# A change to a kernel

A Trainium2 kernel in raw Bass. Each change is traced through the code before it is run; then its result is given, and at the end why.

## The inputs

From the reference program:

~~~python
D_MODEL = 1024
BATCH = 1
SEQ = 1024
DEPTH = 1
LRU_WIDTH = 5 * D_MODEL // 4
LRU_BLOCKS = 16
LRU_BLOCK = LRU_WIDTH // LRU_BLOCKS
CONV_WIDTH = 4
LRU_C = 8.0
RW_HEAD = 64
RW_WIDTH = D_MODEL
RW_HEADS = RW_WIDTH // RW_HEAD
RW_DECAY_LORA = 64
RW_AAA_LORA = 64
RW_MV_LORA = 32
RW_GATE_LORA = 160
RW_LN_EPS = 64e-5
ATT_HEAD = 64
ATT_HEADS = D_MODEL // ATT_HEAD
ATT_KV_HEADS = ATT_HEADS // 4
ATT_GROUP = ATT_HEADS // ATT_KV_HEADS
ATT_WIDTH = ATT_HEADS * ATT_HEAD
KV_WIDTH = ATT_KV_HEADS * ATT_HEAD
WINDOW = 128
BLOCK = 128
D_FF = -(-8 * D_MODEL // (3 * 256)) * 256
N_BRANCH = 3
RMS_EPS = 1e-6
QK_EPS = 1e-6
NEG_INF = -1e30
RW_SIZES = (RW_WIDTH, RW_WIDTH, RW_WIDTH, RW_DECAY_LORA, RW_AAA_LORA, RW_GATE_LORA)
RW_COLS = sum(RW_SIZES)
RW_POINTS = tuple(int(v) for v in np.cumsum(RW_SIZES)[:-1])
IN_SIZES = (LRU_WIDTH, LRU_WIDTH, RW_COLS, ATT_WIDTH, KV_WIDTH, KV_WIDTH, N_BRANCH * D_MODEL)
IN_COLS = sum(IN_SIZES)
~~~

The reference program's inputs, by name, type and shape:

~~~text
x: float32 [1, 1024, 1024]
c: float32 [1, 1024]
w_ada: float32 [1, 1024, 6144]
b_ada: float32 [1, 6144]
w_in: float32 [1, 1024, 10528]
conv_w: float32 [1, 4, 1280]
conv_b: float32 [1, 1280]
lru_wa: float32 [1, 16, 80, 80]
lru_ba: float32 [1, 1280]
lru_wx: float32 [1, 16, 80, 80]
lru_bx: float32 [1, 1280]
lru_lambda: float32 [1, 1280]
w_lru_o: float32 [1, 1280, 1024]
rw_mu: float32 [1, 3360]
rw_w0: float32 [1, 1024]
rw_w2: float32 [1, 64, 1024]
rw_a0: float32 [1, 1024]
rw_a2: float32 [1, 64, 1024]
rw_g2: float32 [1, 160, 1024]
rw_kk: float32 [1, 1024]
rw_ka: float32 [1, 1024]
rw_rk: float32 [1, 1024]
rw_ln_w: float32 [1, 1024]
rw_ln_b: float32 [1, 1024]
rw_v0: float32 [0, 1024]
rw_v1: float32 [0, 1024, 32]
rw_v2: float32 [0, 32, 1024]
w_rw_o: float32 [1, 1024, 1024]
q_gain: float32 [1, 64]
k_gain: float32 [1, 64]
sinks: float32 [1, 16]
w_att_o: float32 [1, 1024, 1024]
w_out: float32 [1, 1024, 1024]
w_ffn_in: float32 [1, 1024, 5632]
w_ffn_out: float32 [1, 2816, 1024]
~~~

## The kernel

This version passes the check below. Parts that the changes do not touch are left out, as marked.

~~~python
import math
from contextlib import ExitStack
import numpy as np
import concourse.bass as bass
from concourse import mybir
F32 = mybir.dt.float32
F32R = mybir.dt.float32r
I32 = mybir.dt.int32
ALU = mybir.AluOpType
ACT = mybir.ActivationFunctionType
AX = mybir.AxisListType
P = 128
T = 1024
# ... lines 14 to 17 left out
LRU_G = 5
# ... lines 19 to 23 left out
CHUNK = 64
CHUNKS = T // CHUNK
LEVELS = int(math.log2(CHUNK))
# ... lines 27 to 41 left out
C_ID, C_BD, C_ONE, C_ATT, C_AM, C_E2, C_RST, C_LV = 0, 128, 256, 384, 896, 1024, 1088, 2112
C_N = C_LV + 2 * LEVELS * CHUNK
# ... lines 44 to 71 left out
        at = C_LV + 2 * lv * CHUNK
# ... lines 73 to 89 left out
        at = BASE[name] + c
        self.slot = at % 2
        self.before = i * PER[name] + at
        self.loads = i * (PER[name] // 2) + at // 2 - STREAM_START // 2
def build(nc, a, out):
    ctx = ExitStack()
    with ctx:
        def sb(name, shape, dt=F32):
            return ctx.enter_context(nc.sbuf_tensor(name, shape, dt))
        def sem(name):
            return ctx.enter_context(nc.semaphore(name))
        def dram(name, rows):
            return nc.dram_tensor(name, (rows, T), F32, kind="Internal").ap()
        y_a, y_b, y_c, gates = dram("y_a", LRU_W), dram("y_b", RW_W), dram("y_c", D), dram("gates_sig", 3 * D)
        x_hi = sb("x_hi", [P, KT, T], F32R)
        x_lo = sb("x_lo", [P, KT, T], F32R)
# ... lines 106 to 119 stand in the diff
        headsum = keep[:, C_BD:C_BD + P]
        ones = keep[:, C_ONE:C_ONE + P]
        def carve(sizes):
            at, got = 0, {}
            for name, n in sizes:
                got[name] = arena[:, at:at + n]
                at += n
            assert at <= ARENA, at
            return got
# ... lines 129 to 142 left out
        def made_by(engine, *names):
            got = [sem(n) for n in names]
            engine_sems[engine] += got
            return got if len(got) > 1 else got[0]
# ... lines 147 to 160 left out
        def wait_alone(eng):
            eng.sem_inc(passed[eng.engine.name], 1)
        def upto(n):
            return max(n, 0) + 1 if isinstance(n, int) else n + 1
# ... lines 165 to 167 left out
        def load_block(sp, blk, src, width):
            n = src.shape[1] * width
            dst = w_raw[:, blk.slot, 0:n].rearrange("p (k m) -> p k m", m=width)
            sp.wait_ge(s_wsplit, upto(blk.before - 1))
            wait_alone(sp)
            sp.dma_start(dst, src).then_inc(s_w[blk.slot], 16)
        def split_block(pool, blk, n):
# ... lines 175 to 180 left out
            nc.gpsimd.tensor_tensor(lo, raw, hi.bitcast(F32), ALU.subtract).then_inc(s_wsplit, 1)
        def three_passes(dst, w, x, first, last):
            (wh, wl), (xh, xl) = w, x
            n = len(dst)
            for m, (wp, xp) in enumerate(((wh, xh), (wh, xl), (wl, xh))):
                for h in range(n):
                    ins = nc.tensor.matmul(dst[h], wp, xp[h], start=first and m == 0, stop=last and m == 2)
            return ins
        def dense(pe, blk, width=P, tiles=KT, first=0, ready=None, after=None, used=None):
            pe.wait_ge(s_wsplit, upto(blk.before + 1))
            dst = [ps[0:width, 2 * blk.slot + h, :] for h in range(2)]
# ... lines 192 to 221 left out
        def load_parameters(act):
            for src, dst in (("rw_w0", PR_W0), ("rw_a0", PR_A0), ("rw_kk", PR_KK), ("rw_ka", PR_KA), ("rw_rk", PR_RK),
                             ("rw_ln_w", PR_LNW), ("rw_ln_b", PR_LNB)):
                act.dma_start(row_rw[dst:dst + 8, :], a[src][0].rearrange("(t p) -> t p", p=P)).then_inc(s_par, 16)
# ... lines 226 to 229 left out
            for src, dst in (("conv_b", LP_CB), ("lru_ba", LP_BA), ("lru_bx", LP_BX), ("lru_lambda", LP_LAM)):
                act.dma_start(row_lru[dst:dst + LRU_T, :], a[src][0].rearrange("(t p) -> t p", p=P)).then_inc(s_par, 16)
            act.dma_start(sinks_b, a["sinks"].broadcast_to([P, 16])).then_inc(s_par, 16)
        gain_sem = sem("gains_loaded")
        def load_gains(sp):
            for col, name in ((0, "q_gain"), (1, "k_gain")):
# ... lines 236 to 243 stand in the diff
        al, rt = rw["ar"][:, 0:T], rw["ar"][:, T:2 * T]
        chunked = lambda ap: ap.rearrange("p (c n) -> p c n", c=CHUNKS)
        ar = rw["ar"].rearrange("p (s c n) -> p c s n", s=2, c=CHUNKS)
        scratch = arena[:, rw_at["t1"]:rw_at["t1"] + 4 * T]
        tk = scratch.rearrange("p (c q n) -> p c q n", c=CHUNKS, q=4)
        TK_V, TK_B, TK_K, TK_A = range(4)
        am = rw["am"].rearrange("p (c q n) -> p c q n", c=CHUNKS, q=4)
        AM_BA, AM_BR, AM_KA, AM_KR = range(4)
# ... lines 252 to 254 left out
        HEADS = (slice(0, 64), slice(64, 128))
        def batch(B):
            return slice(B * BATCH, (B + 1) * BATCH)
        def blocks_of(ap, lv, odd):
# ... lines 259 to 269 stand in the diff
        (r_tk, r_am, r_x0, r_y1, r_xu, r_ak, r_w, r_qmg, r_s, r_y) = made_by(
            "pe", "tokens_major_done", "pair_products_done", "level0_product_done", "level_product_done", "level_update_done", "ak_v_done",
            "solve_done", "q_m_and_g_done", "state_done", "y_batch_done")
        (a_xp, a_sa, a_sqk, a_gate, a_g, a_exp, a_f, a_wa) = made_by(
            "act", "rw_stream_copied", "rw_sigmoids_ready", "rw_kk_squared", "gate_ready", "rw_g_ready",
            "rw_exponentials", "rw_state_scale", "rw_lora_in_ready")
# ... lines 276 to 282 stand in the diff
        lr = carve([("xp", T + 8), ("xa", LRU_G * T), ("ga", T), ("gx", T), ("aa", T), ("a2", T), ("gy", T), ("ya", T),
                    ("gw", LRU_G * 4 * P), ("ada", 2 * 1024), ("acc", 1024), ("halo", 2 * T)])
        LRU_ARENA = 14 * T + 8 + 20 * P + 2048 + 1024
        halo = lr["halo"].rearrange("p (s n) -> p s n", s=2)
        HALO_DONE = (1, 3, 5, 7, 8)
        l_halo = made_by("act", "lru_halo_ready")
# ... lines 289 to 298 left out
        l_ev, l_sa, l_rt, l_exp = made_by("act", "lru_block_evacuated", "lru_gates_ready", "lru_root_ready", "lru_decay_ready")
        l_pe, l_ada = made_by("pe", "lru_gates_done", "ada_sums_taken")
# ... lines 301 to 394 left out
        def _(sp):
# ... lines 396 to 401 left out
            for part, (n0, n1) in enumerate(ADA_PARTS):
                for n in range(n0, n1):
# ... lines 404 to 406 left out
                    sp.dma_start(ada_w0[:, n % ADA_SLOTS, :], src).then_inc(s_ada[part], 16)
# ... lines 408 to 410 left out
            sp.dma_start(rw["am"][:, 0:C_N - C_AM], a["consts"][:, C_AM:C_N]).then_inc(s_mask, 16)
            w2, a2, g2 = a["rw_w2"][0], a["rw_a2"][0], a["rw_g2"][0]
            with sp.Fori(0, PAIRS) as i:
                for c in range(3):
                    load_block(sp, Block("rwkv", c, i), cols(w_in, COL_RW + c * RW_W + i * P, P), P)
                sp.wait_ge(r_g, upto(i))
                wait_alone(sp)
# ... lines 418 to 424 stand in the diff
                for nm, q in (("lru_wa", 0), ("lru_wx", 1)):
                    for b, side, r0, r1, br, o0, o1, bo in PIECES_OF[j]:
                        src = a[nm][0, bass.ds(g * 8 + b, 1), br:br + r1 - r0, bo:bo + o1 - o0].rearrange("o n m -> (o n) m")
                        sp.dma_start(gw[r0:r1, j, q, abs(side), o0:o1], src).then_inc(s_gw[j], 16)
            with sp.Fori(0, TURNS["lru"]) as g:
                for c, (kind, j) in enumerate(LRU_ORDER):
# ... lines 431 to 447 left out
            for gg in range(GROUPS):
                b = Block("att", 3 * gg)
                dst = w_raw[:, b.slot, :].rearrange("p (k s m) -> p k s m", k=KT, s=2)
                sp.wait_ge(s_wsplit, upto(b.before - 1))
                for s in range(2):
                    src = cols(w_in, COL_K + 256 * s + HEAD * gg, HEAD)
                    sp.dma_start(dst[:, :, s, :], src).then_inc(s_w[b.slot] if s else s_kfirst, 16)
# ... lines 455 to 494 left out
            def load_down(blk, turn, part):
                rows = wo[bass.ds(turn * (2 * P), 2 * P), part * 512:(part + 1) * 512].rearrange("(k p) m -> p k m", p=P)
# ... lines 497 to 499 left out
            with sp.Fori(0, TURNS["ffn"]) as i:
                for part in range(2):
                    sp.wait_ge(m_ss, upto(3 + part))
# ... lines 503 to 505 left out
                for part in range(2):
                    load_down(Block("ffn", 4 + part, i), i, part)
            for part in range(2):
                load_up(Block("ffn_last", part), 2 * TURNS["ffn"] + 1, part)
            for part in range(2):
                load_down(Block("ffn_last", 2 + part), TURNS["ffn"], part)
# ... lines 512 to 516 left out
        def _(pool):
            seed(pool, "pool")
            def split_turns(name, sizes):
                with pool.Fori(0, TURNS[name]) as i:
                    for c, n in enumerate(sizes):
                        split_block(pool, Block(name, c, i), n)
            for c, n in enumerate((1024, 1024, 256)):
                split_block(pool, Block("lora", c), n)
# ... lines 525 to 532 stand in the diff
            split_turns("lru", [1024] * (2 * LRU_G))
            for c in range(PER["att"]):
                if c % 3 == 0:
                    pool.wait_ge(s_kfirst, (c // 3 + 1) * 16)
# ... lines 537 to 547 left out
        def _(pe):
            mm = nc.tensor.matmul
# ... lines 550 to 575 left out
            for k in range(KT):
# ... lines 577 to 580 left out
                for blk in lora:
                    w = [t[:, blk.slot, k * P:(k + 1) * P] for t in (w_hi, w_lo)]
                    x = [[t[:, k, h * 512:(h + 1) * 512] for h in range(2)] for t in (x_hi, x_lo)]
                    ins = three_passes([ps[:, 2 * blk.slot + h, :] for h in range(2)], w, x, k == 0, k == KT - 1)
# ... lines 585 to 587 left out
            dense(pe, Block("lora", 2), width=32)
            pe.wait_ge(a_xp, upto(2))
            def sums(dst_bank, lhs, x):
                for h in range(2):
                    ins = mm(ps[:, dst_bank + h, :], lhs, x[:, h * 512:(h + 1) * 512], start=True, stop=True)
# ... lines 593 to 600 stand in the diff
                    mm(ps[:, 4 + h, :], rw["lw"][0:64, :], rw["wa"][0:64, hs], start=True, stop=True)
                    ins = mm(ps[:, 6 + h, :], rw["lw"][64:128, :], rw["wa"][64:128, hs], start=True, stop=True)
                ins.then_inc(r_lwa, 1)
                pe.wait_ge(a_gate, upto(i * 3))
# ... lines 605 to 607 left out
                def key_squares(k):
# ... lines 609 to 612 left out
                    if k < 4:
                        for c in range(CHUNKS // 4 * k, CHUNKS // 4 * (k + 1)):
                            for hp in HEADS:
                                ins = mm(ps[hp, 4, c:c + 1], rw["bv"][hp, c * CHUNK:(c + 1) * CHUNK], ones[hp, 0:1], start=True, stop=True)
                        if k == 3:
                            ins.then_inc(r_kks, 1)
# ... lines 619 to 626 stand in the diff
                dense(pe, Block("rwkv", 3, i), after=key_squares)
                pe.wait_ge(a_xp, upto(XP0 + i * 3 + 3))
                dense(pe, Block("rwkv", 4, i))
                pe.wait_ge(v_kn, upto(i * 2 + 1))
# ... lines 631 to 635 left out
                each = [[(c, h, hp) for c in range(B * BATCH, (B + 1) * BATCH) for h, hp in enumerate(HEADS)] for B in range(2)]
                for B in range(2):
# ... lines 638 to 640 left out
                    for j in range(4 * B, 4 * B + 4):
                        tok = slice(j * P, (j + 1) * P)
                        for q, src in enumerate((rw["v"], rw["bn"], rw["kt"], al)):
                            ins = pe.transpose(ps[:, j, q * P:(q + 1) * P], src[:, tok], ident)
                    ins.then_inc(r_tk, 1)
                for quarter in range(4):
# ... lines 647 to 649 left out
                    for c in range(4 * quarter, 4 * quarter + 4):
                        for src, at in ((rw["bn"], 0), (rw["kt"], 2 * CHUNK)):
                            for hp in HEADS:
                                dst = ps[hp, c // 2, c % 2 * 256 + at:c % 2 * 256 + at + 2 * CHUNK]
# ... lines 654 to 691 left out
                for B in range(2):
                    pe.wait_ge(v_xu, upto(xu_count(i, LEVELS - 1, B, 1)))
# ... lines 694 to 750 left out
            def lru_gates(g, j):
# ... lines 752 to 758 left out
                rows = slice(0 if j + 1 < LRU_G else 64, P if j > 0 else 64)
                for q in range(2):
                    for h in range(2):
                        hs = slice(h * 512, (h + 1) * 512)
# ... lines 763 to 980 left out
            def down(name, c0, i, turn):
                pe.wait_ge(m_hl, upto(turn * 2 + 2))
                for m in range(8):
# ... lines 984 to 990 left out
                    dst = [ps[:, 4 + 2 * (m % 2) + h, :] for h in range(2)]
# ... lines 992 to 1036 left out
        def _(act):
# ... lines 1038 to 1055 left out
            for t in range(8):
                fn(xs[:, t, :], xs[:, t, :], ACT.Copy, scale=rstd[:, t:t + 1]).then_inc(p0_act, 1)
            act.wait_ge(lam_s, upto(2))
            fn(rate2, rate, ACT.Exp, scale=-1.0).then_inc(p0_act, 1)
            for k in range(KT):
                act.wait_ge(h_tmp, upto(k + 1))
                fn(x_hi[:, k, :], h_tmpb[:, k % 2, :], ACT.Copy).then_inc(h_hi, 1)
            xp = rw["xp"]
            def copy_stream(blk, count, mixed, width=P):
                act.wait_ge(s_dense, upto(blk.before + 1))
                act.wait_ge(v_mix, upto(mixed))
                fn(halves(xp[0:width, 1:T + 1]), ps[0:width, 2 * blk.slot:2 * blk.slot + 2, :], ACT.Copy).then_inc(a_xp, 1)
            act.wait_ge(h_lo, upto(KT))
            for c, width in enumerate((P, P, 32)):
                copy_stream(Block("lora", c), c, 2 * c, width)
# ... lines 1071 to 1079 stand in the diff
                    copy_stream(Block("rwkv", s, i), None, XM0 + i * 6 + 2 * s)
                def gate(c):
                    blk = Block("rwkv", 3 + c, i)
                    act.wait_ge(s_dense, upto(blk.before + 1))
                    act.wait_ge(s_gst, upto(i * 48 + c * 16))
                    fn(halves(rw["gs"]), pair_of(blk.slot), ACT.Sigmoid).then_inc(a_gate, 1)
                    act.wait_ge(a_gate, upto(i * 3 + c + 1))
                    act.dma_start(gates[bass.ds(c * D + i * P, P), :], rw["gs"]).then_inc(s_gst, 16)
# ... lines 1088 to 1093 stand in the diff
                act.wait_ge(v_c, upto(i * VC + PREP.index("before") + 1))
                fn(rw["sig"], rw["sig"], ACT.Exp, scale=-DECAY).then_inc(a_exp, 1)
                act.wait_ge(s_yb, upto(i * 16))
                fn(rw["t2"], rw["L"], ACT.Exp, scale=-DECAY).then_inc(a_exp, 1)
                act.wait_ge(a_exp, upto(i * 3 + 2))
                fn(rw["L"], rw["L"], ACT.Exp, scale=DECAY).then_inc(a_exp, 1)
                stream(1)
                act.wait_ge(v_c, upto(i * VC + PREP.index("kk") + 1))
                fn(rw["bv"], rw["t1"], ACT.Square).then_inc(a_sqk, 1)
                stream(2)
                act.wait_ge(r_g, upto(i + 1))
                fn(halves(rw["g"]), ps[:, 6:8, :], ACT.Copy).then_inc(a_g, 1)
                gate(0)
                gate(1)
                for B in range(2):
                    act.wait_ge(r_tk, upto(i * 2 + B + 1))
                    for b0 in (4 * B, 4 * B + 2):
                        for h, hp in enumerate(HEADS):
                            src = ps[0:64, b0:b0 + 2, :].rearrange("p j (q h n) -> p j q h n", q=4, h=2)[:, :, :, h, :]
                            fn(tk[hp, 2 * b0:2 * b0 + 4:2, :, :], src, ACT.Copy).then_inc(a_tk, 1)
                for B in range(2):
                    act.wait_ge(r_ak, upto(i * 2 + B + 1))
                    fn(am[:, batch(B), AM_KA, :], bank(B, 1), ACT.Copy).then_inc(a_ak, 1)
                for lv in range(1, LEVELS):
                    for B in range(2):
                        act.wait_ge(r_y1, upto(y1_count(i, lv, B)))
                        fn(blocks_of(y1[:, batch(B), :], lv, 0), blocks_of(bank(B, 2), lv, 0), ACT.Copy).then_inc(a_y1, 1)
                act.wait_ge(v_post, upto(i * POST + 2))
                fn(rw["t1"], rw["A"], ACT.Square).then_inc(a_ysq, 1)
# ... lines 1123 to 1126 left out
                for h, hp in enumerate(HEADS):
                    src = ps[0:64, 4:6, :].rearrange("p b (j h n) -> p (b j) h n", j=4, h=2)[:, :, h, :]
                    fn(rw["t2"][hp, :].rearrange("p (j c n) -> p j c n", j=8, c=2)[:, :, 0, :], src, ACT.Copy).then_inc(a_yt, 1)
                act.wait_ge(v_post, upto(i * POST + POST))
                act.dma_start(y_b[bass.ds(i * P, P), :], rw["t2"]).then_inc(s_yb, 16)
# ... lines 1132 to 1135 left out
            for g in range(TURNS["lru"]):
                for c, (kind, j) in enumerate(LRU_ORDER):
                    blk = Block("lru", c, g)
                    lp = lambda row: lru_par[:, bass.ds(g * LRU_G + (row + j), 1)]
                    if kind == "x":
# ... lines 1141 to 1143 left out
                        fn(halves(lr["xp"][:, 3:T + 3]), pair_of(blk.slot), ACT.Copy).then_inc(l_ev, 1)
# ... lines 1145 to 1147 left out
                    if j + 1 < LRU_G:
                        fn(halo[0:64, j % 2, :], xa_t[0:64, j + 1, :], ACT.Copy).then_inc(l_halo, 1)
                    if j > 0:
                        fn(halo[64:128, j % 2, :], xa_t[64:128, j - 1, :], ACT.Copy).then_inc(l_halo, 1)
# ... lines 1152 to 1157 left out
                    fn(halves(lr["ga"]), ps[:, 4:6, :], ACT.Sigmoid, bias=lp(LP_BA)).then_inc(l_sa, 1)
                    fn(halves(lr["gx"]), ps[:, 6:8, :], ACT.Sigmoid, bias=lp(LP_BX)).then_inc(l_sa, 1)
                    act.wait_ge(l_sa, upto(g * (2 * LRU_G) + (2 * j + 2)))
                    fn(lr["a2"], lr["ga"], ACT.Exp, scale=rate2[:, bass.ds(g * LRU_G + j, 1)]).then_inc(l_exp, 1)
                    fn(lr["aa"], lr["ga"], ACT.Exp, scale=rate[:, bass.ds(g * LRU_G + j, 1)]).then_inc(l_exp, 1)
                    act.wait_ge(l_sq, upto(g * LRU_G + (j + 1)))
                    fn(lr["a2"], lr["a2"], ACT.Sqrt, scale=-1.0, bias=one_b).then_inc(l_rt, 1)
            def copy_half(gg, c, h):
# ... lines 1166 to 1176 left out
                fn(tile[:, h * 512:(h + 1) * 512], ps[:, BANK_D + h, :], ACT.Copy).then_inc(t_cp, 1)
            def copy_part(m, h):
# ... lines 1179 to 1184 left out
                fn(p0[:, m, h * 512:(h + 1) * 512], ps[:, BANK_D + h, :], ACT.Copy).then_inc(t_cp, 1)
# ... lines 1186 to 1189 left out
            def kv_tokens(gg, hb):
# ... lines 1191 to 1193 left out
                fn(akv[:, gg % 3, 1 + 4 * hb:5 + 4 * hb, :], ps[:, BANK_X, :].rearrange("p (b d) -> p b d", b=4), ACT.Copy).then_inc(t_v, 1)
# ... lines 1195 to 1197 left out
            def k_scaled(gg, hb):
# ... lines 1199 to 1201 left out
                fn(ak[:, gg % 2, P + hb * 512:P + (hb + 1) * 512], ps[:, BANK_X, :], ACT.Copy, scale=at_["gk"]).then_inc(t_k2, 1)
# ... lines 1203 to 1215 left out
            def probs_copy(U):
                act.wait_ge(t_pt, upto(U + 1))
                act.wait_ge(t_o, upto(U - 1))
                fn(halves(apt[:, U % 2, :]), ps[:, BANK_P:BANK_P + 2, :], ACT.Copy).then_inc(t_ptc, 1)
            def out_copy(U):
# ... lines 1221 to 1224 left out
                fn(ayc[:, t, n0 * P:(n0 + 2) * P], ps[:, BANK_O, 0:256], ACT.Copy).then_inc(t_oc, 1)
# ... lines 1226 to 1228 left out
            def high_y(g, k):
# ... lines 1230 to 1232 left out
                fn(x_hi[:, HALF * (g % 2) + k, :], yraw[n % Y_SLOTS], ACT.Copy).then_inc(m_hi, 1)
# ... lines 1234 to 1278 left out
            def x_channels(t):
                act.wait_ge(m_ev, upto(EV0[BR[FIRST_WITH_X][0]]))
                act.wait_ge(m_pe, upto(t + 1))
                fn(x2[:, :, t * P:(t + 1) * P], ps[:, 4 + 2 * (t % 2):6 + 2 * (t % 2), :].rearrange("p b (k n) -> p (b k) n", n=P), ACT.Copy).then_inc(m_xt, 1)
            def high_mix(m):
                act.wait_ge(m_ev, upto(EV0["ob1"] + M_EV["ob1"] * (m + 1)))
                fn(x_hi[:, (HALF * (len(BR) % 2) + m) % KT, :], mix[:, m, :], ACT.Copy).then_inc(m_hi, 1)
# ... lines 1286 to 1308 left out
            def high_unscaled(k):
                fn(x_hi[:, (HALF + k) % KT, :], x2[:, k, :], ACT.Copy, scale=mod[:, MOD_SC2 + k:MOD_SC2 + k + 1]).then_inc(m_hi, 1)
# ... lines 1311 to 1326 left out
            fn(halves(factor), ps[:, 6:8, :], ACT.Copy).then_inc(m_rt, 1)
# ... lines 1328 to 1341 left out
            def hidden_high(tile, t):
                act.wait_ge(m_act, upto(tile + 1))
                fn(hid_hi[:, t, :], mt[:, t, :], ACT.Copy).then_inc(m_hh, 1)
# ... lines 1345 to 1353 left out
            for m in range(8):
                act.wait_ge(m_op, upto(m + 1))
                fn(mix[:, :, m * P:(m + 1) * P], ps[:, LAST_BANK[m]:LAST_BANK[m] + 2, :].rearrange("p b (t n) -> p (b t) n", n=P), ACT.Copy).then_inc(m_o, 1)
        @blockctx.vector
        def _(dve):
# ... lines 1359 to 1380 left out
            for part, (n0, n1) in enumerate(ADA_PARTS):
                for n in range(n0, n1):
                    c_k, acc = mod[:, 48 + n // 2:49 + n // 2], ada_acc0[:, n % 2, :]
                    if n == n0:
                        dve.wait_ge(s_ada[part], 16 * (n1 - n0))
# ... lines 1386 to 1394 left out
            def ada_add(part):
                c0, c1 = ADA_COLS[part]
                dve.wait_ge(ada_pe, upto(part + 1))
                v.tensor_tensor(mod[:, c0:c1], ps[:, part, c0:c1], mod[:, c0:c1], ALU.add).then_inc(ada_out, 1)
# ... lines 1399 to 1401 left out
            def modulate(k):
# ... lines 1403 to 1405 left out
                v.tensor_scalar(halves(h_tmpb[:, k % 2, :]), pair_of(2 + k % 2), mod[:, MOD_SC1 + k:MOD_SC1 + k + 1], mod[:, MOD_SH1 + k:MOD_SH1 + k + 1],
                                ALU.mult, ALU.add).then_inc(h_tmp, 1)
            modulate(0)
            ada_add(2)
            for k in range(KT):
# ... lines 1411 to 1415 left out
                v.tensor_tensor(x_lo[:, k, :], h_tmpb[:, k % 2, :], x_hi[:, k, :].bitcast(F32), ALU.subtract).then_inc(h_lo, 1)
            dve.wait_ge(h_lo, upto(KT))
            v.memset(rw["xp"][:, 0:1], 0.0).then_inc(v_zero, 1)
            dve.wait_ge(v_zero, upto(1))
            def level_mask(lv, o):
                m = lv_mask[:, (2 * lv + o) * CHUNK:(2 * lv + o + 1) * CHUNK].bitcast(I32).unsqueeze(1).broadcast_to([P, BATCH, CHUNK])
                return blocks_of(m, lv, o)
            xp = rw["xp"]
            def mix_stream(copied, mixed, dst, mu, width=P):
                dve.wait_ge(a_xp, upto(copied))
                x0, x1 = xp[0:width, 0:T], xp[0:width, 1:T + 1]
                v.tensor_tensor(dst, x0, x1, ALU.subtract).then_inc(v_mix, 1)
# ... lines 1428 to 1442 stand in the diff
            dve.wait_ge(p0_act, upto(19))
            step(v.tensor_scalar(z, e, 2.0, None, ALU.add))
            step(v.reciprocal(z, z))
            step(v.tensor_tensor(z, z, e, ALU.mult))
            step(v.tensor_tensor(z2, z, z, ALU.mult))
            step(v.tensor_scalar(acc, z2, 2.0 / 19, 2.0 / 17, ALU.mult, ALU.add))
            for m in (15, 13, 11, 9, 7, 5, 3, 1):
                step(v.tensor_tensor(acc, acc, z2, ALU.mult))
                step(v.tensor_scalar(acc, acc, 2.0 / m, None, ALU.add))
            step(v.tensor_tensor(acc, acc, z, ALU.mult))
            step(v.tensor_scalar(z, lam, -1.0, 0.0, ALU.mult, ALU.max))
            step(v.tensor_tensor(acc, acc, z, ALU.add))
            step(v.tensor_scalar(rate, acc, -8.0, None, ALU.mult))
            step(v.tensor_scalar(rate2, acc, -16.0, None, ALU.mult))
            for k, val in enumerate((64e-5, 1.0)):
                step(v.memset(bias_t[:, k + 1:k + 2], val))
            assert steps[0] == 9 + SOFT - 1, steps[0]
            with dve.Fori(0, PAIRS) as i:
                par = lambda c: rw_par[:, bass.ds(i + c, 1)]
                count = [0]
                def prep(name, ins, wait=True):
                    assert PREP[count[0]] == name
                    count[0] += 1
                    ins.then_inc(v_c, 1)
                    if wait:
                        dve.wait_ge(v_c, upto(i * VC + count[0]))
                def mixed(s, dst):
                    mix_stream(XP0 + i * 3 + s + 1, XM0 + i * 6 + 2 * s, dst, par(PR_MU + 8 * s))
# ... lines 1471 to 1477 stand in the diff
                prep("df", v.tensor_tensor(df.unsqueeze(2), Lc[:, :, CHUNK - 1:CHUNK], mid.unsqueeze(2), ALU.subtract))
                prep("ff", v.tensor_tensor(df[:, 0:CHUNKS - 1], df[:, 0:CHUNKS - 1], mid[:, 1:CHUNKS], ALU.add))
                prep("Lc", v.tensor_tensor(Lc, Lc, mid.unsqueeze(2).broadcast_to([P, CHUNKS, CHUNK]), ALU.subtract))
                prep("before", v.tensor_tensor(sig, L, sig, ALU.subtract))
                mixed(1, kt)
                prep("kk", v.tensor_scalar(t1, kt, par(PR_KK), None, ALU.mult))
                dve.wait_ge(a_sa, upto(i * 2 + 2))
                prep("gain", v.tensor_scalar(bn, A, -1.0, par(PR_KA), ALU.add, ALU.mult))
                prep("k", v.scalar_tensor_tensor(kt, bn, 1.0, kt, ALU.add, ALU.mult))
                prep("b", v.scalar_tensor_tensor(bn, t1, -1.0, A, ALU.mult, ALU.mult))
                prep("rk", v.scalar_tensor_tensor(rw["y1"], rt, par(PR_RK), kt, ALU.mult, ALU.mult))
                dve.wait_ge(a_exp, upto(i * 3 + 1))
                prep("al", v.tensor_tensor(al, t1, sig, ALU.mult), wait=False)
                dve.wait_ge(a_exp, upto(i * 3 + 2))
                prep("rt", v.tensor_tensor(rt, rt, t2, ALU.mult), wait=False)
                dve.wait_ge(a_exp, upto(i * 3 + 3))
                prep("bt", v.tensor_tensor(bn, bn, L, ALU.mult), wait=False)
                prep("kt", v.tensor_tensor(kt, kt, L, ALU.mult), wait=False)
# ... lines 1496 to 1513 left out
                for k in range(4):
                    dve.wait_ge(r_am, upto(i * 4 + k + 1))
                    v.tensor_tensor(rw["am"][:, k * T:(k + 1) * T].rearrange("p (c n) -> p c n", n=2 * CHUNK),
                                    ps[:, 2 * k:2 * k + 2, :].rearrange("p b (c n) -> p (b c) n", n=2 * CHUNK),
                                    am_mask.unsqueeze(1).broadcast_to([P, 8, 2 * CHUNK]), ALU.mult).then_inc(v_am, 1)
                    if k % 2 == 1:
                        B = k // 2
                        part = am[:, batch(B), AM_BA, :]
                        dve.wait_ge(v_am, upto(i * 6 + 3 * B + 2))
                        v.tensor_tensor(part, part, kn_b[:, batch(B), :], ALU.mult).then_inc(v_am, 1)
                dve.wait_ge(x_id, upto(i + 1))
                for B in range(2):
                    dve.wait_ge(v_am, upto(i * 6 + 3 * B + 3))
                    wait_alone(dve)
                    v.copy_predicated(blocks_of(xx[:, 1, batch(B), :], 0, 1), level_mask(0, 1), blocks_of(am[:, batch(B), AM_BA, :], 0, 1)).then_inc(v_x0, 1)
# ... lines 1529 to 1539 left out
                for B in range(2):
                    for n, dst in enumerate((tk[:, batch(B), TK_A, :], am[:, batch(B), AM_KA, :])):
                        dve.wait_ge(r_w, upto(i * 4 + 2 * B + n + 1))
                        v.tensor_tensor(dst, bank(B, 3 - n), kn_b[:, batch(B), :], ALU.mult).then_inc(v_w, 1)
                for B in range(2):
                    dve.wait_ge(r_qmg, upto(i * 6 + 3 * B + 1))
                    v.tensor_tensor(qq[:, batch(B), :], bank(B, 1), eye.unsqueeze(1).broadcast_to([P, BATCH, CHUNK]), ALU.add).then_inc(v_qmg, 1)
                    dve.wait_ge(r_qmg, upto(i * 6 + 3 * B + 2))
                    v.tensor_tensor(ffm[:, batch(B), :], bank(B, 2), rw["ff"][:, batch(B)].unsqueeze(2).broadcast_to([P, BATCH, CHUNK]), ALU.mult).then_inc(v_qmg, 1)
                    dve.wait_ge(r_qmg, upto(i * 6 + 3 * B + 3))
                    v.tensor_tensor(gt[:, batch(B), :], bank(B, 0), gt[:, batch(B), :], ALU.add).then_inc(v_qmg, 1)
                for B in range(2):
                    dve.wait_ge(v_qmg, upto(i * 6 + 3 * B + 2))
                    for c in range(max(1, B * BATCH), min((B + 1) * BATCH, CHUNKS - 1)):
                        dve.wait_ge(r_s, upto(i * STEPS + c))
                        v.scalar_tensor_tensor(SS[:, c + 1, :], bank(B, 3)[:, c % BATCH, :], rw["ff"][:, c:c + 1], ffm[:, c, :], ALU.mult, ALU.add).then_inc(v_s, 1)
# ... lines 1556 to 1580 left out
            v.memset(lr["xp"][:, 0:3], 0.0).then_inc(l_z, 1)
            v.memset(lr["gw"], 0.0).then_inc(gw_zero, 1)
            xpv, gx, a2, aa, ya, gy = (lr[k] for k in ("xp", "gx", "a2", "aa", "ya", "gy"))
            def conv(g, j):
# ... lines 1585 to 1588 left out
                v.tensor_scalar(xa, xpv[:, 3:3 + T], lp(LP_CW + 3 * LRU_T), lp(LP_CB), ALU.mult, ALU.add).then_inc(l_cv, 1)
                for q in range(3):
                    dve.wait_ge(l_cv, upto(g * (4 * LRU_G) + (4 * j + q + 1)))
                    v.scalar_tensor_tensor(xa, xpv[:, q:q + T], lp(LP_CW + q * LRU_T), xa, ALU.mult, ALU.add).then_inc(l_cv, 1)
# ... lines 1593 to 1604 left out
            def later_ada_add(g, u):
                dve.wait_ge(l_ada, upto(g * ADA_U + (u + 1)))
                cols8 = mod[:, bass.ds(g * (8 * ADA_U) + (16 + 8 * u), 8)]
                v.tensor_tensor(cols8, ps[:, ADA_BANK[u], 0:8], cols8, ALU.add).then_inc(ada_out, 1)
# ... lines 1609 to 1617 left out
            def recur(g, j):
                dve.wait_ge(l_u, upto(g * (3 * LRU_G) + (3 * j + 2)))
                dve.wait_ge(l_exp, upto(g * (2 * LRU_G) + (2 * j + 2)))
                v.tensor_tensor_scan(gx, aa, gx, 0.0, ALU.mult, ALU.add).then_inc(l_u, 1)
# ... lines 1622 to 1654 left out
            def k_sums(gg):
# ... lines 1656 to 1661 left out
                v.tensor_reduce(at_["kss"], kk3, AX.X, ALU.add).then_inc(t_n, 1)
# ... lines 1663 to 1673 left out
            def peaks(U):
# ... lines 1675 to 1683 left out
                v.tensor_tensor(sc, ps[:, BANK_S:BANK_S + 2, :].rearrange("p h (n k) -> p h n k", n=2), mask, ALU.add).then_inc(t_d, 1)
# ... lines 1685 to 1692 left out
                v.tensor_tensor(sm[:, SM_SINK, :, :], by_sink(sinks_b, gg, t), neg, ALU.add).then_inc(t_d, 1)
            def divide(U):
                sm, sc = asm[:, U % 4, :, :, :], asc[:, U % 3, :, :, :]
                dve.wait_ge(t_e, upto(U * 5 + 5))
                v.tensor_tensor(sm[:, SM_DEN, :, :], sm[:, SM_SUM, :, :], sm[:, SM_SINK, :, :], ALU.add).then_inc(t_dc, 1)
# ... lines 1698 to 1701 left out
            def low_y(g, k):
                at = HALF * (g % 2) + k
                dve.wait_ge(m_hi, upto(Y0[g] + k + 1))
                v.tensor_tensor(x_lo[:, at, :], yraw[(Y0[g] + k) % Y_SLOTS], x_hi[:, at, :].bitcast(F32), ALU.subtract).then_inc(m_lo, 1)
# ... lines 1706 to 1724 left out
            v.tensor_scalar(mod[:, MOD_SC2:MOD_SC2 + 8], mod[:, MOD_SC2:MOD_SC2 + 8], 1.0, None, ALU.add).then_inc(ada_fix, 1)
# ... lines 1726 to 1728 left out
            def low_mix(m):
                at = (HALF * (len(BR) % 2) + m) % KT
                dve.wait_ge(m_hi, upto(NY + m + 1))
                v.tensor_tensor(x_lo[:, at, :], mix[:, m, :], x_hi[:, at, :].bitcast(F32), ALU.subtract).then_inc(m_lo, 1)
            for g, (nm, kts, _, _, _, gi) in enumerate(BR):
                for m in range(8):
# ... lines 1735 to 1748 left out
                    elif gi is None:
                        if m == 0:
                            dve.wait_ge(t_cp, upto(6 * GROUPS + 2 * EARLY))
                        v.tensor_tensor(halves(partial), pair_of(blk.slot), halves(p0[:, m, :] if m < EARLY else partial), ALU.add).then_inc(m_ev, 1)
                    elif g == FIRST_GATED:
                        v.tensor_tensor(halves(t), pair_of(blk.slot), halves(partial), ALU.add).then_inc(m_ev, 1)
# ... lines 1755 to 1757 left out
                    else:
# ... lines 1759 to 1761 left out
                        v.tensor_tensor(acc, acc, t, ALU.add).then_inc(m_ev, 1)
            def residual(half, m):
# ... lines 1764 to 1766 left out
                v.scalar_tensor_tensor(r, pair_of(blk.slot), mod[:, MOD_G1 + m:MOD_G1 + m + 1], r, ALU.mult, ALU.add).then_inc(m_res, 1)
# ... lines 1768 to 1774 left out
            def low_unscaled(k):
                dve.wait_ge(m_hi, upto(NY + KT + k + 1))
                at = (HALF + k) % KT
                v.scalar_tensor_tensor(x_lo[:, at, :], x2[:, k, :], mod[:, MOD_SC2 + k:MOD_SC2 + k + 1], x_hi[:, at, :].bitcast(F32), ALU.mult, ALU.subtract).then_inc(m_lo, 1)
            def add_square(k):
                dve.wait_ge(m_sq, upto(k + 1))
                dve.wait_ge(m_n, upto(k - 1))
                v.tensor_tensor(x2_acc, x2_acc, mt[:, k % 2, :], ALU.add).then_inc(m_n, 1)
# ... lines 1783 to 1806 left out
            def first_product():
# ... lines 1808 to 1814 left out
                v.scalar_tensor_tensor(mt[:, 0, :], gtl[:, 1, :], sh_col[:, 1:2], gtl[:, 0, :], ALU.add, ALU.mult).then_inc(m_act, 1)
            dve.wait_ge(m_rt, upto(2))
            normed(0)
            for k in range(KT):
# ... lines 1819 to 1823 left out
                v.scalar_tensor_tensor(x_lo[:, (HALF + k) % KT, :], mt[:, k % 2, :], mod[:, MOD_SH2 + k:MOD_SH2 + k + 1], x_hi[:, (HALF + k) % KT, :].bitcast(F32), ALU.add, ALU.subtract).then_inc(m_nh, 1)
# ... lines 1825 to 1833 left out
            def hidden_low(tile, t):
                dve.wait_ge(m_act, upto(tile + 1))
                dve.wait_ge(m_hh, upto(tile + 1))
                v.tensor_tensor(hid_lo[:, t, :], mt[:, t, :], hid_hi[:, t, :].bitcast(F32), ALU.subtract).then_inc(m_hl, 1)
            def add_down(name, c0, i, turn):
                for m in range(8):
# ... lines 1840 to 1847 left out
                    v.scalar_tensor_tensor(r, ps[:, at:at + 2, :], mod[:, MOD_G2 + m:MOD_G2 + m + 1], r, ALU.mult, ALU.add).then_inc(m_dn, 1)
# ... lines 1849 to 1875 left out
~~~

## The check

Each version is built for the chip and then run in the instruction-level simulator with its race detector on. The run must end, and the outputs must be finite and agree with the reference within bounds. A version can fail by a data race, a semaphore race, a deadlock, NaN or inf, wrong values, a read of memory that it has not written, or a refusal by the build. The simulator fills memory that was never written with NaN and refuses most reads of bytes that still belong to an earlier tile. The race detector takes semaphore waits and drains, with what follows from them, as order. Queue order serves between TensorE's matmuls and transposes, except in the row-tile case below; on another engine it does not order a compute instruction's write after an earlier compute instruction's read, whatever the distance. It also counts as data races, when nothing orders them, two engines on one PSUM bank and 32-partition quadrant, reads included; two matmuls from different row tiles of one tiling mode into one bank and quadrant; and two Pool instructions in which different Q7 cores both read or both write the same 16 partitions, the cores being counted from each operand's start partition. A wait on an engine's compute instruction covers its earlier compute instructions. Most reads of SBUF or PSUM bytes last written under another tensor's name are refused, padding included.

## Change 1, to the kernel above

~~~diff
--- before.py
+++ after.py
@@ -106,14 +106,15 @@
         w_raw = sb("w_raw", [P, 2, 1024])
         w_hi = sb("w_hi", [P, 2, 1024], F32R)
         w_lo = sb("w_lo", [P, 2, 1024], F32R)
-        hid_hi = sb("hid_hi", [P, 2, T], F32R)
-        hid_lo = sb("hid_lo", [P, 2, T], F32R)
+        hid = sb("hid", [P, 4 * T], F32R)
+        hid_hi, hid_lo = (hid[:, k * 2 * T:(k + 1) * 2 * T].rearrange("p (a n) -> p a n", a=2) for k in range(2))
+        gate_w = sb("gate_w", [P, 3 * P], F32R)
         keep = sb("keep", [P, C_KEEP])
         rw_par = sb("rw_par", [P, P])
         lru_par = sb("lru_par", [P, P])
         mod = sb("mod", [P, 56])
         small = sb("small", [P, 96])
-        ARENA = 25472
+        ARENA = 25344
         arena = sb("arena", [P, ARENA])
         ps = ctx.enter_context(nc.psum_tensor("ps", [P, 8, 512], F32))
         ident = keep[:, C_ID:C_ID + P]
@@ -236,8 +237,8 @@
                 for h in range(2):
                     sp.dma_start(gains[64 * h:64 * h + 64, col:col + 1], a[name].rearrange("a (n o) -> n (a o)", o=1)).then_inc(gain_sem, 16)
         BATCH = CHUNKS // 2
-        rw_at = {"t1": 5 * T + 8}
-        rw = carve([("wa", T), ("g0", T), ("g1", T), ("xp", T + 8), ("A", T), ("t1", T), ("t2", T), ("sig", T), ("L", T),
+        rw_at = {"t1": 4 * T + 8}
+        rw = carve([("wa", T), ("rst", T), ("xp", T + 8), ("A", T), ("t1", T), ("t2", T), ("sig", T), ("L", T),
                     ("ar", 2 * T), ("bn", T), ("kt", T), ("v", T), ("bv", T), ("g", T), ("gs", T),
                     ("lw", P), ("lg0", P), ("lg1", P), ("df", 2 * CHUNKS), ("ff", CHUNKS), ("kn", CHUNKS), ("ym", CHUNKS), ("yv", CHUNKS),
                     ("am", 4 * T), ("xx", 2 * T), ("y1", T)])
@@ -259,11 +260,13 @@
             return ap.rearrange("p c (b two e) -> p c b two e", two=2, e=2 ** lv)[..., odd, :]
         def bank(B, n, rows=slice(0, P)):
             return ps[rows, 4 * B + (n + 2) % 4, :].rearrange("p (c n) -> p c n", n=CHUNK)
-        masks = hid_hi[:, :, :].rearrange("p a n -> p (a n)")
+        masks, g0_hi, g0_lo, g1_s = (hid[:, k * T:(k + 1) * T] for k in range(4))
         am_mask = masks[:, 0:2 * CHUNK].bitcast(F32)
         eye = masks[:, 2 * CHUNK:3 * CHUNK].bitcast(F32)
-        reset = masks[:, 3 * CHUNK:3 * CHUNK + T].bitcast(F32)
-        lv_mask = hid_lo[:, :, :].rearrange("p a n -> p (a n)")[:, 0:2 * LEVELS * CHUNK]
+        lv_mask = masks[:, 3 * CHUNK:3 * CHUNK + C_N - C_LV]
+        lg0_hi, lg0_lo, lg1_s = (gate_w[:, k * P:(k + 1) * P] for k in range(3))
+        THIRDS = [slice(32 * k, 32 * k + 32) for k in range(3)]
+        G1_ROWS = slice(0, 96)
         s_mask, s_lw = sem("masks_loaded"), sem("lora_weights_loaded")
         mask_ready = made_by("dve", "masks_ready")
         (r_lwa, r_kks, r_g, r_bon, r_yt) = made_by("pe", "rw_lora_done", "rw_kk_sums", "rw_g_done", "rw_bonus_sums", "rw_y_transposed")
@@ -276,7 +279,7 @@
         (a_tk, a_y1, a_ak, a_yt, a_ysq, a_yr) = made_by(
             "act", "tokens_major_first_half", "level_product_ready", "ak_v_ready", "y_first_chunks",
             "y_squared", "y_root")
-        x_id = made_by("pool", "inverse_started")
+        x_id, l_split = made_by("pool", "inverse_started", "lora_gate_weights_split")
         (v_mix, v_kn, v_c, v_fin, v_tk, v_am, v_x0, v_xu, v_w, v_qmg, v_s, v_post, v_zero) = made_by(
             "dve", "rw_stream_mixed", "rw_kk_scale_ready", "rw_prep", "rw_bonus_ready", "tokens_major_second_half", "pair_products_ready", "level0_ready",
             "level_ready", "solve_ready", "q_m_and_g_ready", "state_ready", "rw_post", "rw_zeroed")
@@ -418,7 +421,8 @@
                 sp.dma_start(rw["lw"][0:64, :], w2[:, bass.ds(i * P, P)]).then_inc(s_lw, 16)
                 sp.dma_start(rw["lw"][64:128, :], a2[:, bass.ds(i * P, P)]).then_inc(s_lw, 16)
                 sp.dma_start(rw["lg0"], g2[0:P, bass.ds(i * P, P)]).then_inc(s_lw, 16)
-                sp.dma_start(rw["lg1"][0:32, :], g2[P:160, bass.ds(i * P, P)]).then_inc(s_lw, 16)
+                for rows in THIRDS:
+                    sp.dma_start(rw["lg1"][rows, :], g2[P:160, bass.ds(i * P, P)]).then_inc(s_lw, 16)
                 for c in range(3):
                     load_block(sp, Block("rwkv", 3 + c, i), cols(w_in, COL_G + c * D + i * P, P), P)
             def load_gate_weights(g, j):
@@ -525,8 +529,19 @@
             with pool.Fori(0, PAIRS) as i:
                 for c in range(6):
                     split_block(pool, Block("rwkv", c, i), 1024)
+                    if c == 2:
+                        pool.wait_ge(s_lw, i * 96 + 96)
+                        pool.wait_ge(r_g, upto(i))
+                        wait_alone(pool)
+                        nc.gpsimd.tensor_copy(lg0_hi, rw["lg0"]).then_inc(l_split, 1)
+                        nc.gpsimd.tensor_copy(lg1_s[G1_ROWS, :], rw["lg1"][G1_ROWS, :]).then_inc(l_split, 1)
+                        pool.wait_ge(l_split, upto(i * 4 + 2))
+                        wait_alone(pool)
+                        nc.gpsimd.tensor_tensor(lg0_lo, rw["lg0"], lg0_hi.bitcast(F32), ALU.subtract).then_inc(l_split, 1)
+                        low = THIRDS[2]
+                        nc.gpsimd.tensor_tensor(lg1_s[low, :], rw["lg1"][low, :], lg1_s[low, :].bitcast(F32), ALU.subtract).then_inc(l_split, 1)
                     if c == 1:
-                        pool.wait_ge(mask_ready, upto(2))
+                        pool.wait_ge(mask_ready, upto(3))
                         pool.wait_ge(r_w, upto(i * 4))
                         wait_alone(pool)
                         nc.gpsimd.tensor_copy(rw["xx"].rearrange("p (c n) -> p c n", n=CHUNK), eye.unsqueeze(1).broadcast_to([P, 2 * CHUNKS, CHUNK])).then_inc(x_id, 1)
@@ -593,8 +608,8 @@
                 return ins
             with pe.Fori(0, PAIRS) as i:
                 dense(pe, Block("rwkv", 0, i))
-                pe.wait_ge(a_wa, upto(3))
-                pe.wait_ge(s_lw, i * 64 + 64)
+                pe.wait_ge(a_wa, upto(4))
+                pe.wait_ge(s_lw, i * 96 + 96)
                 pe.wait_ge(v_post, upto(i * POST))
                 for h in range(2):
                     hs = slice(h * 512, (h + 1) * 512)
@@ -619,8 +634,13 @@
                     if k in (4, 5):
                         h = k - 4
                         hs = slice(h * 512, (h + 1) * 512)
-                        mm(ps[:, 6 + h, :], rw["lg0"], rw["g0"][:, hs], start=True, stop=False)
-                        ins = mm(ps[:, 6 + h, :], rw["lg1"][0:32, :], rw["g1"][0:32, hs], start=False, stop=True)
+                        if h == 0:
+                            pe.wait_ge(a_wa, upto(6))
+                            pe.wait_ge(v_zero, upto(4))
+                            pe.wait_ge(l_split, upto(i * 4 + 4))
+                            wait_alone(pe)
+                        three_passes([ps[:, 6 + h, :]], (lg0_hi, lg0_lo), ([g0_hi[:, hs]], [g0_lo[:, hs]]), True, False)
+                        ins = mm(ps[:, 6 + h, :], lg1_s[G1_ROWS, :], g1_s[G1_ROWS, hs], start=False, stop=True)
                         if h == 1:
                             ins.then_inc(r_g, 1)
                 pe.wait_ge(a_xp, upto(XP0 + i * 3 + 2))
@@ -1071,9 +1091,16 @@
                 act.wait_ge(v_mix, upto(2 * c + 2))
                 if c == 0:
                     fn(rw["wa"][0:64, :], rw["wa"][0:64, :], ACT.Tanh).then_inc(a_wa, 1)
+                elif c == 1:
+                    fn(rw["A"], rw["A"], ACT.Sigmoid).then_inc(a_wa, 1)
+                    act.wait_ge(a_wa, upto(2))
+                    fn(g0_hi, rw["A"], ACT.Copy).then_inc(a_wa, 1)
                 else:
-                    t = rw["g0"] if c == 1 else rw["g1"][0:32, :]
+                    t = rw["t1"][THIRDS[0], :]
                     fn(t, t, ACT.Sigmoid).then_inc(a_wa, 1)
+                    act.wait_ge(a_wa, upto(4))
+                    for part in (0, 2):
+                        fn(g1_s[THIRDS[part], :], t, ACT.Copy).then_inc(a_wa, 1)
             with act.Fori(0, PAIRS) as i:
                 par = lambda c: rw_par[:, bass.ds(i + c, 1)]
                 def stream(s):
@@ -1088,6 +1115,7 @@
                 stream(0)
                 act.wait_ge(r_lwa, upto(i + 1))
                 fn(halves(rw["sig"]), ps[:, 4:6, :], ACT.Sigmoid, bias=par(PR_W0)).then_inc(a_sa, 1)
+                act.wait_ge(v_zero, upto(4))
                 fn(halves(rw["A"]), ps[:, 6:8, :], ACT.Sigmoid, bias=par(PR_A0)).then_inc(a_sa, 1)
                 act.wait_ge(v_c, upto(i * VC + PREP.index("ff") + 1))
                 fn(rw["ff"], rw["df"][:, 0:CHUNKS], ACT.Exp, scale=-DECAY).then_inc(a_f, 1)
@@ -1428,15 +1456,20 @@
                 dve.wait_ge(v_mix, upto(mixed + 1))
                 v.scalar_tensor_tensor(dst, dst, mu, x1, ALU.mult, ALU.add).then_inc(v_mix, 1)
                 dve.wait_ge(v_mix, upto(mixed + 2))
-            for c, (dst, width) in enumerate(((rw["wa"], P), (rw["g0"], P), (rw["g1"][0:32, :], 32))):
+            for c, (dst, width) in enumerate(((rw["wa"], P), (rw["A"], P), (rw["t1"][THIRDS[0], :], 32))):
                 mix_stream(c + 1, 2 * c, dst, rw_par[0:width, PR_MU_WA + c:PR_MU_WA + c + 1], width)
                 if c == 1:
                     dve.wait_ge(s_mask, 16)
-                    v.tensor_copy(hid_lo[:, :, :].rearrange("p a n -> p (a n)")[:, 0:2 * LEVELS * CHUNK], rw["am"][:, C_LV - C_AM:C_N - C_AM]).then_inc(mask_ready, 1)
-                    v.tensor_copy(masks[:, 0:C_LV - C_AM], rw["am"][:, 0:C_LV - C_AM]).then_inc(mask_ready, 1)
+                    v.tensor_copy(lv_mask, rw["am"][:, C_LV - C_AM:C_N - C_AM]).then_inc(mask_ready, 1)
+                    v.tensor_copy(masks[:, 0:3 * CHUNK], rw["am"][:, 0:C_RST - C_AM]).then_inc(mask_ready, 1)
+                    v.tensor_copy(rw["rst"], rw["am"][:, C_RST - C_AM:C_LV - C_AM]).then_inc(mask_ready, 1)
                     v.memset(rw["y1"], 0.0).then_inc(v_zero, 1)
-                    dve.wait_ge(mask_ready, upto(2))
+                    dve.wait_ge(mask_ready, upto(3))
                     dve.wait_ge(v_zero, upto(2))
+            dve.wait_ge(a_wa, upto(3))
+            v.tensor_tensor(g0_lo, rw["A"], g0_hi.bitcast(F32), ALU.subtract).then_inc(v_zero, 1)
+            dve.wait_ge(a_wa, upto(6))
+            v.tensor_tensor(g1_s[THIRDS[1], :], rw["t1"][THIRDS[0], :], g1_s[THIRDS[0], :].bitcast(F32), ALU.subtract).then_inc(v_zero, 1)
             e, z = rate2, small[:, 66:66 + LRU_T]
             z2 = lsc[:, 0:LRU_T]
             acc = lsc[:, 16:16 + LRU_T]
@@ -1471,7 +1504,7 @@
                 t1, t2, A, L, sig, bn, kt = (rw[n] for n in ("t1", "t2", "A", "L", "sig", "bn", "kt"))
                 mixed(0, rt)
                 dve.wait_ge(a_sa, upto(i * 2 + 1))
-                prep("L", v.tensor_tensor_scan(L, reset, sig, 0.0, ALU.mult, ALU.add))
+                prep("L", v.tensor_tensor_scan(L, rw["rst"], sig, 0.0, ALU.mult, ALU.add))
                 Lc, df, mid = chunked(L), rw["df"][:, 0:CHUNKS], rw["df"][:, CHUNKS:2 * CHUNKS]
                 m = CHUNK // 2 - 1
                 prep("mid", v.tensor_copy(mid.unsqueeze(2), Lc[:, :, m:m + 1]))
~~~

### Trace

1. Hunks in order.
- Allocation: `hid_hi`/`hid_lo` become views of one F32R tensor `hid` [P, 4T]; new `gate_w` [P, 384] F32R; `ARENA` 25472 to 25344.
- Carve: `g0`, `g1` replaced by `rst`; `rw_at["t1"]` = 4T+8.
- Views: `masks`, `g0_hi`, `g0_lo`, `g1_s` are the quarters of `hid`; `lg0_hi`, `lg0_lo`, `lg1_s` the thirds of `gate_w`; `THIRDS`, `G1_ROWS`.
- New Pool semaphore `l_split`.
- SP: `lg1` loaded three times, `s_lw` gets 96 per trip.
- Pool: splits `lg0`, `lg1` at c == 2; `mask_ready` wait 3.
- PE: waits `a_wa` 4, `s_lw` 96; gate product in three passes plus one 96-row matmul, banks 6 and 7.
- ACT: sigmoids in `A` and `t1[0:32]`, copies to `g0_hi`, `g1_s`; `a_wa` reaches 6.
- ACT loop: wait `v_zero` 4 before writing `A`.
- DVE: mixes into `A`, `t1`; three mask copies; two subtracts on `v_zero`.
- DVE scan reads `rw["rst"]`.

2. Space and offsets. `gate_w` adds 1536 bytes, the arena loses 512: net 1024 bytes per partition. The full total cannot be formed, since `C_KEEP` is left out. The carve holds wa, rst, xp, A, t1, t2, sig, L (8T+8), ar (2T), six tiles (6T), am, xx, y1 (7T): 23T+8 = 23560, plus 384 and 96, giving 24040, under 25344. Offset of `t1`: T+T+(T+8)+T = 4T+8, as written. `LRU_ARENA` = 14336+8+2560+3072 = 19976 also fits. The carves of later phases are left out.

3. Masks. C_RST − C_AM = 1088 − 896 = 192 = 3·CHUNK. C_N − C_LV = 768, so `lv_mask` ends at 960, inside the 1024 of `masks`. C_LV − C_RST = 1024 = T for `rst`. All three copies increment `mask_ready`; DVE and Pool wait for 3. The scan reads `rst` after `dve.wait_ge(mask_ready, upto(3))`, so the moved read has its writer.

4. `s_lw`. Six DMAs of 16 per trip: 96, 192, ..., 768 at i = 7. Trip i+1's DMAs sit behind `sp.wait_ge(r_g, upto(i))`; r_g of trip i follows PE's wait `s_lw >= i*96+96` and `l_split` 4i+4, which follows Pool's own wait on `s_lw`. Can trip i+1's increments meet Pool's wait for trip i? They are issued only after r_g, hence after Pool passed that wait. The same chain keeps SP from overwriting `lg0`/`lg1` while Pool reads them.

5. Pool split. `l_split` counts 4 per trip; waits are 4i+2 on Pool and 4i+4 on PE. Rewriting `gate_w` on trip i follows `pool.wait_ge(r_g, upto(i))`, so PE's reads of trip i−1 are done. Deadlock question: Pool needs `s_lw`, whose DMAs need r_g of trip i−1 and loads of blocks 0 to 2; PE needs `l_split` only within block 3, at k = 4. Nothing Pool waits on lies after that point, so no cycle forms.

6. Q7 cores within a trip. Core k serves 16 partitions counted from the operand's start. The two copies start at partition 0 on both sides. They touch `lg0` and `lg1`, different bytes, with core k on partitions 16k onward in both. After `pool.wait_ge(l_split, upto(i*4+2))` come the `lg0_lo` subtract (start 0) and the `low` subtract (start 64, rows 64:96). In the first, cores 4 and 5 read and write partitions 64 to 95; in the second, cores 0 and 1 read and write partitions 64 to 95. No wait lies between the two. The check counts as a race two Pool instructions in which different cores both read or both write the same 16 partitions. Do they need the same bytes? The rule as stated names partitions only. Read literally, the pair `tensor_tensor(lg0_lo, ...)` and `tensor_tensor(lg1_s[low, :], ...)` meets it: cores 4 and 0 both read partitions 64 to 79. The Trainium skill's GPSIMD Engine Reference warns that consecutive Pool instructions are no barrier between cores, but its measured hazard is on shared data. Here the bytes differ (`lg0_lo` columns 128:256, `lg1_s` columns 256:384; `lg0` against `lg1`).

7. The same question on shared bytes. The `low` subtract reads `lg1[64:96]` and writes `lg1_s[64:96]` with cores 0, 1; the copy of the same trip did so with cores 4, 5, ordered by the wait 4i+2. The copy of trip i+1 follows r_g of trip i, which follows `l_split` 4i+4. The next Pool instruction, `split_block` for c = 3, has its waits left out and works on `w_raw`. Every same-byte pair is ordered; only the disjoint-byte pair of step 6 stays open.

8. `a_wa`: tanh 1, sigmoid `A` 2, `g0_hi` 3, sigmoid `t1` 4, copies 5 and 6. PE's first wait for 4 covers the tanh on `wa`. DVE reads `A` and `g0_hi` after 3, `t1` and `g1_s[0:32]` after 6. The `g1_s[32:64]` subtract has both inputs starting at partition 0, so the equal-start rule of the VectorE page in the Trainium skill is met; the output at 32 is a quadrant start. The ACT copy from rows 0:32 to 64:96 is a shift of the kind the `tk[hp, ...]` copy makes, quadrant aligned.

9. `v_zero`: xp memset 1, y1 memset 2, subtracts 3 and 4. PE waits 4 and `a_wa` 6 before reading all of `g0_hi`, `g0_lo`, `g1_s[0:96]`. Is `A` overwritten early? ACT's sigmoid into `A` follows `act.wait_ge(v_zero, upto(4))`, which also covers ACT's own copy read through DVE's wait on `a_wa` 3. `t1` is next written by prep "kk" on DVE. It follows `a_wa` 6 for ACT's reads, and the self-waits on `v_c` cover DVE's earlier subtract. Other uses of `v_zero` in the left-out lines cannot be seen.

10. Values. Weight rows are (hi, hi, lo), activation rows (hi, lo, hi): the 96-row product gives hi·hi + hi·lo + lo·hi. `three_passes(..., True, False)` starts the group once, in bank 6+h; the last matmul accumulates with `start=False`. Both operands are F32R, start at partition 0, and rows 96:128 are never read. Only hi is rounded by copy and lo by subtract into F32R, written by compute engines, not by DMA.

11. Later reuse of `hid` by `hidden_high`/`hidden_low` is under the single name `hid`, long after the last r_g; `rst` in the arena is not inside `scratch` (4104 onward) nor any other tile of the `rw` carve.

12. Weighing. Counts, offsets and all same-byte orders close. Two doubts remain: the unwaited pair of Pool subtracts with start partitions 0 and 64, and the 1024 bytes of growth. The first is a race only if the core rule ignores columns; the pair shares no byte of any operand. The riskiest same-byte access is the `lg1_s[low, :]` subtract on cores 0 and 1, closed by `pool.wait_ge(l_split, upto(i * 4 + 2))`. A pass is expected, with a Pool data race the likeliest failure.

Verdict before the run: it passes the check (chance of passing: 62 in 100).

### Result

The version failed with a data race.

~~~text
RaceCondition: Serialization hazard (Pool instruction with Q7 core 4 reading SBUF partitions 64-79 then Pool instruction with Q7 core 0 reading SBUF partitions 64-79): the earlier instruction is Pool instruction #21 and engine Pool is only synchronized with Pool instructions through #20 when the current instruction issues; two Q7 cores both reading, or both writing, the same 16 SBUF partitions at the same time can corrupt data and hang the Pool engine (seen on trn2 hardware). Make the Pool engine wait for the earlier instruction's completion before it issues the current one.
Earlier instruction:
I-1115 :  PL TensorTensor out=[dt.float32r@gate_w_set+128:[[384, 128], [1, 128]]] in=[dt.float32@arena_set+16520:[[25344, 128], [1, 128]], dt.float32@gate_w_set:[[384, 128], [1, 128]]] op=AluOpType.subtract  update:S[lora_gate_weights_split]++1
Current instruction:
I-1116 :  PL TensorTensor out=[dt.float32r@gate_w_set+24832:[[384, 32], [1, 128]]] in=[dt.float32@arena_set+1638664:[[25344, 32], [1, 128]], dt.float32@gate_w_set+24832:[[384, 32], [1, 128]]] op=AluOpType.subtract  update:S[lora_gate_weights_split]++1
~~~

## Trying a fix

Step 6 found it: the `lg0_lo` subtract (I-1115) reads partitions 64-79 with core 4, the `low` subtract (I-1116), started at 64, with core 0. Taking `THIRDS[0]` aligns the cores here and against `split_block`'s likely full-height successor; one wait between the subtracts would leave the latter pair open.

~~~diff
--- before.py
+++ after.py
@@ -539,5 +539,5 @@
                         wait_alone(pool)
                         nc.gpsimd.tensor_tensor(lg0_lo, rw["lg0"], lg0_hi.bitcast(F32), ALU.subtract).then_inc(l_split, 1)
-                        low = THIRDS[2]
+                        low = THIRDS[0]
                         nc.gpsimd.tensor_tensor(lg1_s[low, :], rw["lg1"][low, :], lg1_s[low, :].bitcast(F32), ALU.subtract).then_inc(l_split, 1)
                     if c == 1:
~~~

Every printed Pool operand of the split now starts at partition 0, so each core keeps its own 16 partitions. Weight rows become (lo, hi, hi) against activations (hi, lo, hi), the same three products in another order. The copies are still covered by `upto(i * 4 + 2)`; counts and space do not change. What remains is a later fault that the early stop hid, such as an arena reuse in left-out lines; a pass is likely. Chance of passing: 84 in 100.

The patched version passed the check.

The run confirms the start-0 placement, with all three products kept; the patched version was not run on a chip. The patch cures the fault by matching cores to partitions. It adds no wait and gives up nothing of the change. That one wait between the subtracts would leave a second pair open rests on left-out lines of `split_block` and was not run.

## Why change 1 failed

The deciding rule comes from the check's description and the message: different Q7 cores both reading, or both writing, the same 16 partitions need a wait, whatever the columns. Before the change no printed Pool operand started away from partition 0, and PE read `lg0` and `lg1` without a Pool split.

The message says the pair can corrupt data and hang Pool on trn2.

The trace in hindsight. Step 6 found the pair and read the rule literally. Step 12 weighed it wrongly: "The first is a race only if the core rule ignores columns; the pair shares no byte of any operand." That condition was met; the fault was to expect a pass all the same, as if the detector needed shared bytes. The check's wording names partitions only and includes two reads, which share no data hazard even on the same bytes, so the rule cannot be about data overlap. With starts 0 and 64 and no wait between the two `tensor_tensor` lines, the race should have decided the forecast. Step 7 also set aside the `split_block` for c = 3 because it "works on `w_raw`"; by the same rule other bytes do not clear it, though its waits are left out. The row pairing of step 10 holds, and it also shows the way out: the low weight rows can stand in the first third, because the activation rows there are high too, as the patched version uses.

To carry over. When a change adds or moves a Pool instruction whose operands start at a different partition from those of another Pool instruction, adjacent or not, map cores from each operand's start partition. Where different cores both read or both write the same 16 partitions, look for a wait that covers the earlier one's completion before the later one issues. Disjoint columns or tensors do not clear the pair under this check.
